# A change to a kernel

A Trainium2 kernel in raw Bass. Each change is traced through the code before it is run; then its result is given, and at the end why.

## The inputs

From the reference program:

~~~python
D_MODEL = 1024
BATCH = 1
SEQ = 256
DEPTH = 2
N_MIXERS = 2
MIX_WIDTH = D_MODEL
MEM_TOKENS = 256
MEM_HEADS = 4
MEM_WIDTH = MIX_WIDTH // 4
MEM_HEAD_DIM = MEM_WIDTH // MEM_HEADS
MAIN_WIDTH = MIX_WIDTH - MEM_WIDTH
ML_HEADS = 4
ML_HEAD_DIM = MAIN_WIDTH // ML_HEADS
ML_CHUNK = 64
CONV_WIDTH = 4
MLA_HEADS = 6
MLA_NOPE = 128
MLA_ROPE = 64
MLA_QK = MLA_NOPE + MLA_ROPE
MLA_V = MAIN_WIDTH // MLA_HEADS
Q_LORA = 384
KV_LORA = 128
ROPE_THETA = 10000.0
Q_BLOCK = 128
D_FF = 3584
N_EXPERTS = 8
TOP_K = 2
EPS = 1e-6
ML_IN = 4 * MAIN_WIDTH + 2 * ML_HEADS + MEM_WIDTH
MLA_IN = Q_LORA + KV_LORA + MLA_ROPE + MEM_WIDTH
kernel_name = "hybrid_mlstm_mla_memory_moe"
_drawn_inputs = setup_inputs
def setup_inputs(seed: int = 0) -> dict:
    key = jax.random.key(seed)
    ks = iter(jax.random.split(key, 48))
    f32 = jnp.float32
    nrm = lambda shape, fan_in: jax.random.normal(next(ks), shape, f32) * fan_in ** -0.5
    gain = lambda n: 1.0 + 0.02 * jax.random.normal(next(ks), (n,), f32)
    x = jax.random.normal(next(ks), (BATCH, SEQ, D_MODEL), f32)
    mem = jax.random.normal(next(ks), (BATCH, MEM_TOKENS, D_MODEL), f32)
    offset = jax.random.randint(next(ks), (BATCH, 1), 0, 1024, dtype=jnp.int32)
    positions = offset + jnp.arange(SEQ, dtype=jnp.int32)[None, :]
    return {
        "x": x, "mem": mem, "positions": positions,
        "mem_norm": gain(D_MODEL), "w_mem_kv": nrm((D_MODEL, 2 * MEM_WIDTH), D_MODEL),
        "ln_mix0": gain(D_MODEL), "w_in0": nrm((D_MODEL, ML_IN), D_MODEL),
        "conv_w0": nrm((CONV_WIDTH, 2 * MAIN_WIDTH), CONV_WIDTH),
        "b_i0": 0.1 * jax.random.normal(next(ks), (ML_HEADS,), f32),
        "b_f0": 3.0 + 0.1 * jax.random.normal(next(ks), (ML_HEADS,), f32),
        "h_norm0": gain(ML_HEAD_DIM), "mq_norm0": gain(MEM_HEAD_DIM), "mk_norm0": gain(MEM_HEAD_DIM),
        "w_out0": nrm((MIX_WIDTH, D_MODEL), MIX_WIDTH),
        "ln_ffn0": gain(D_MODEL), "w_gate0": nrm((D_MODEL, D_FF), D_MODEL),
        "w_up0": nrm((D_MODEL, D_FF), D_MODEL), "w_down0": nrm((D_FF, D_MODEL), D_FF),
        "ln_mix1": gain(D_MODEL), "w_in1": nrm((D_MODEL, MLA_IN), D_MODEL),
        "cq_norm1": gain(Q_LORA), "ckv_norm1": gain(KV_LORA),
        "w_uq1": nrm((Q_LORA, MLA_HEADS * MLA_QK), Q_LORA),
        "w_ukv1": nrm((KV_LORA, MLA_HEADS * (MLA_NOPE + MLA_V)), KV_LORA),
        "q_norm1": gain(MLA_QK), "k_norm1": gain(MLA_QK),
        "mq_norm1": gain(MEM_HEAD_DIM), "mk_norm1": gain(MEM_HEAD_DIM),
        "w_out1": nrm((MIX_WIDTH, D_MODEL), MIX_WIDTH),
        "ln_ffn1": gain(D_MODEL), "w_router1": nrm((D_MODEL, N_EXPERTS), D_MODEL),
        "we_gate1": nrm((N_EXPERTS, D_MODEL, D_FF), D_MODEL),
        "we_up1": nrm((N_EXPERTS, D_MODEL, D_FF), D_MODEL),
        "we_down1": nrm((N_EXPERTS, D_FF, D_MODEL), D_FF),
    }
def setup_inputs(seed=0):
    import zlib
    import numpy as np
    out = dict(_drawn_inputs(seed))
    spreads = {}
    factors = {'mem_norm': 3.296,
     'b_i0': 64.0,
     'mq_norm0': 8.0,
     'mk_norm0': 4.388,
     'ln_mix1': 3.004,
     'cq_norm1': 4.691,
     'ckv_norm1': 3.122,
     'q_norm1': 2.763,
     'k_norm1': 4.873,
     'mq_norm1': 8.0,
     'mk_norm1': 8.0,
     'ln_ffn1': 4.959}
    for name, (base, spread) in spreads.items():
        noise = np.random.default_rng([zlib.crc32(name.encode()), seed]).standard_normal(out[name].shape)
        drawn = base * np.exp(spread * noise) if base else spread * noise
        out[name] = __import__('jax').numpy.asarray(drawn.astype(out[name].dtype))
    for name, factor in factors.items():
        out[name] = (out[name] * factor).astype(out[name].dtype)
    return out
~~~

## The kernel

This version passes the check below. Parts that the changes do not touch are left out, as marked.

~~~python
from contextlib import ExitStack
import concourse.bass as bass
from concourse import mybir
F32 = mybir.dt.float32
F32R = mybir.dt.float32r
I32 = mybir.dt.int32
ALU = mybir.AluOpType
ACT = mybir.ActivationFunctionType
AX = mybir.AxisListType.X
P = 128
EPS = 1e-6
ROPE_THETA = 10000.0
# ... lines 13 to 19 left out
RAW_SLOTS = 6
# ... lines 21 to 31 left out
):
    _, S, D = x.shape
    TB = S // P
    KD = D // P
# ... lines 36 to 51 left out
    NE = w_router1.shape[1]
    FF = w_gate0.shape[1]
    FC = 512
    NF = FF // FC
    FB = FC // P
    NU_MAX = 3
    UNITS = NE + NU_MAX
    assert (S, D, MD, LD, AH, QL) == (256, 1024, 64, 192, 6, 384) and FF % FC == 0
    with ExitStack() as ctx:
        sem_of = {}
        def sem(name):
            if name not in sem_of:
                sem_of[name] = ctx.enter_context(nc.semaphore(name))
            return sem_of[name]
        def sb(name, shape, dt=F32, scope=ctx):
            return scope.enter_context(nc.sbuf_tensor(name, shape, dt))
        B = [ctx.enter_context(nc.psum_tensor(f"bank{i}", [P, 512], F32)) for i in range(8)]
# ... lines 69 to 74 left out
        xr = sb("xr", [P, TB, D])
        ident = sb("ident", [P, P])
        ones = sb("ones", [P, P])
        upto = sb("upto", [P, 2, P])
        before = sb("before", [P, P])
        negmask = sb("negmask", [P, 3, P])
# ... lines 81 to 86 stand in the diff
        convw = sb("convw", [P, TAPS * QKB])
        hnorm_bc = sb("hnorm_bc", [P, LD])
        qrope_bc = sb("qrope_bc", [P, ROPE])
        krope_bc = sb("krope_bc", [P, ROPE])
# ... lines 91 to 98 stand in the diff
        stat = sb("stat", [P, 5, 40])
        kmT = sb("kmT", [P, 2, S])
        vm = sb("vm", [P, TB, MEMW])
        small = sb("small", [P, 64])
        msmall = sb("msmall", [P, 4, TB * MH])
        rows, at = {}, 0
# ... lines 105 to 109 left out
        G = {name: a for name, (a, _) in rows.items()}
        y = xr
        qmT = sb("qmT", [P, 2, S])
        part = ExitStack()
# ... lines 114 to 125 left out
        part = ExitStack()
# ... lines 127 to 140 left out
        part = ExitStack()
        with part:
            aT_hi = sb("aT_hi", [P, FB, S], F32R, scope=part)
            aT_lo = sb("aT_lo", [P, FB, S], F32R, scope=part)
            silu_g = sb("silu_g", [P, FB * S], scope=part)
            act_f = sb("act_f", [P, FB * S], scope=part)
            ys_hi = sb("ys_hi", [P, D], F32R, scope=part)
# ... lines 148 to 167 stand in the diff
        x_rows = nc.dram_tensor("x_rows", [S + P, D], F32, kind="Internal").ap()
# ... lines 169 to 198 left out
        first, chunks = chunks, chunks_b
# ... lines 200 to 210 left out
        C_MOE = C_IN1 + len(chunks)
        sizes = {i: s for i, (s, _) in enumerate(first)} | {C_IN1 + i: s for i, (s, _) in enumerate(chunks)}
        straight = {i: v for i, (_, v) in enumerate(first)} | {C_IN1 + i: v for i, (_, v) in enumerate(chunks)}
        UP, DOWN = (KD // 2, FC), (2, D)
# ... lines 215 to 225 left out
        TERMS = ((0, 0), (0, 1), (1, 0))
        xT = (xT_hi, xT_lo)
        wS = (w_hi, w_lo)
        aT = (aT_hi, aT_lo)
        F = lambda ap: ap.bitcast(F32)
# ... lines 231 to 233 left out
        TILE_OUT0, TILE_IN1, TILE_OUT1 = 5, 7, 15
        tile_bank = lambda t, tb: B[4 + 2 * (t % 2) + tb]
        def copied(t):
            return t + 1 if t <= TILE_OUT0 else t
# ... lines 238 to 272 left out
                def step(c, f, last=None, more=more):
                    for w in (gate, up):
                        for j in range(2):
                            fetch(c, UP, w(j, f), more)
                            c += 1
                    if last is not None:
                        for j in range(2):
                            fetch(c, DOWN, down(j, last), more)
                            c += 1
# ... lines 282 to 317 left out
            sp.wait_ge(sem("units_known"), 1)
# ... lines 319 to 327 left out
        def _(pool):
            n = 0
            def step(ins):
                nonlocal n
                n += 1
                ins.then_inc(sem("pool_step"), 1)
# ... lines 334 to 349 left out
            pool.wait_ge(sem("pool_step"), n)
# ... lines 351 to 356 stand in the diff
            for j in range(HALF):
                freq = float(ROPE_THETA ** (-j / HALF))
                step(pool.memset(angle[:, 0, :, j:j + 1], freq))
# ... lines 360 to 367 stand in the diff
            for rows in (x_rows, h_rows):
                pool.dma_start(rows[S:S + P, :], y_out[:, :]).then_inc(sem("scattered"), 16)
            pool.wait_ge(sem("x_rows_here"), 16)
# ... lines 371 to 374 left out
            for u in range(NE - 1):
                pool.wait_ge(sem("slots_known"), u + 2)
                pool.wait_ge(sem("gather_psum"), 2 * u + 2)
                pool.indirect_dma_start(xg[:, :], None, x_rows,
                                        bass.IndirectOffsetOnAxis(ap=rows_next[:, 0:1], axis=0)).then_inc(
# ... lines 380 to 386 left out
            pool.dma_start(h[:, :, :], tokens(h_rows)).then_inc(sem("h_back"), 16)
        @block.tensor
        def _(pe):
            def mm(o, a, b, start, stop, **kw):
                return pe.matmul(o, a, b, start=start, stop=stop, skip_group_check=True, **kw)
            def transpose_rows(src, nk, bank0=0, normed=None, after=None):
                for t in range(TB):
                    if after is not None:
                        pe.wait_ge(sem(after[0]), after[1] + t + 1)
                    if normed is not None:
                        pe.wait_ge(sem("rows_normed"), normed + t + 1)
                    for k in range(0, nk, 2):
                        for kk in (k, k + 1):
                            last = pe.transpose(B[bank0 + k // 2][:, (kk - k) * S + t * P:(kk - k) * S + (t + 1) * P],
                                                src(t, kk), ident[:, :])
                        if t == TB - 1:
                            last.then_inc(sem("xT_psum"), 1)
            def keep_busy(n, bank):
                for _ in range(n):
                    pe.transpose(B[bank][:, 0:P], ident[:, :], ident[:, :])
# ... lines 407 to 431 left out
                            pe.wait_ge(sem("xT_ready"), ready + turn_order[ks[k0] // 2])
# ... lines 433 to 443 left out
                    pe.wait_ge(sem("tile_evacuated"), copied(t - 2))
# ... lines 445 to 448 left out
                pe.wait_ge(sem("tile_evacuated"), copied(t - 2))
# ... lines 450 to 467 left out
            pe.wait_ge(sem("xT_ready"), 2)
            columns(full(C_MEM, 512), 512, B[0:2], ready=0)
            pe.wait_ge(sem("xT_ready"), 6)
            proj(full(C_GM, 264), 264, ready=4)
            def gates_turned():
                pe.wait_ge(sem("tile_evacuated"), 1)
# ... lines 474 to 579 left out
            pe.wait_ge(sem("tile_evacuated"), 3)
# ... lines 581 to 592 left out
                        pe.wait_ge(sem("xT_ready"), ready + max(j + 1, 2))
# ... lines 594 to 647 left out
                pe.wait_ge(sem("tile_evacuated"), copied(TILE_IN1))
# ... lines 649 to 653 left out
            pe.wait_ge(sem("tile_evacuated"), copied(TILE_IN1 + 1))
# ... lines 655 to 664 left out
            pe.wait_ge(sem("tile_evacuated"), copied(TILE_IN1 + 7))
# ... lines 666 to 744 left out
            pe.wait_ge(sem("xT_ready"), 23)
            values(2)
            probs_turned(4)
# ... lines 748 to 786 stand in the diff
                pe.wait_ge(sem("turned"), u + 1)
                pe.wait_ge(sem("slots_known"), u + 1)
                turn(u + 1)
# ... lines 790 to 799 left out
            def e_in(c, which, more):
                for j in range(4):
                    pe.wait_ge(lo_ready, 2 * c + j + 1 + 2 * more)
                    w = [split_piece(x, c + j // 2, UP, j % 2) for x in wS]
                    for i in range(2):
                        k = 2 * j + i
                        for a, b in TERMS:
                            last = mm(B[which][:, :], xT[a][:, k, 0:P], w[b][:, i, :],
                                      start=(k == 0 and (a, b) == (0, 0)), stop=(k == KD - 1 and (a, b) == TERMS[-1]))
                    last.then_inc(piece_used, 1)
            def e_turn(n):
                pe.wait_ge(sem("eact_done"), n + 1)
# ... lines 812 to 825 left out
            def back(v):
                pe.wait_ge(sem("ys_ready"), 2 * v + 2)
                pe.wait_ge(sem("onehotT_ready"), v + 1)
                for t in range(TB):
                    for half in range(2):
                        if t:
                            pe.wait_ge(sem("h_added"), 4 * v + half + 1)
                        for n, ys in enumerate((ys_hi, ys_lo)):
# ... lines 834 to 844 stand in the diff
                def e_step(i, start):
                    c, m = C_MOE + 4, more + 6 * i
                    pe.wait_ge(sem("esilu_done"), n0 + i + 1)
# ... lines 848 to 864 left out
                    return
# ... lines 866 to 877 stand in the diff
            pe.wait_ge(sem("units_known"), 1)
# ... lines 879 to 884 stand in the diff
        def _(act):
            steps = [0]
            def step(ins):
                steps[0] += 1
                ins.then_inc(sem("act_step"), 1)
            def settle():
                act.wait_ge(sem("act_step"), steps[0])
            done = [0]
            def split_high(p, shape, more=0, lap=0):
# ... lines 894 to 898 left out
                act.activation(split_piece(w_hi, c, shape, half), raw_piece(c, shape, half), ACT.Copy).then_inc(hi_ready, 1)
# ... lines 900 to 903 left out
            def sumsq(rows_t, col, junk):
                return act.activation(junk, rows_t, ACT.Square, accum_out=stat[:, 0, col:col + 1])
            def norm_rows(halves_there):
                name, counts = halves_there
                for half in range(2):
                    for t in range(TB):
                        if half == 0:
                            act.wait_ge(sem(name), counts[t])
                        else:
                            rows_added[0] += 1
                            act.wait_ge(sem("rows_added"), rows_added[0])
                        r = slice(half * 512, (half + 1) * 512)
                        sumsq(h[:, t, r], 2 * t + half, xr[:, t, r]).then_inc(sem("sumsq_ready"), 1)
            rows_added = [0]
            def high_T(nk, base, gain, bank0=0, after=None, k0=0):
                for b in range(nk // 2):
                    act.wait_ge(sem("xT_psum"), base + b + 1)
                    if after is not None:
                        act.wait_ge(piece_used, after + b + 1)
                    for kk in range(2):
                        k = 2 * b + kk
                        ins = act.activation(xT_hi[:, k0 + k, :], B[bank0 + b][:, kk * S:(kk + 1) * S], ACT.Copy,
                                             scale=1.0 if gain is None else gains[:, gain + k:gain + k + 1])
                    ins.then_inc(sem("xT_hi_ready"), 1)
# ... lines 928 to 933 left out
                sumsq(mem_rows[t], t, flat3(xT_hi[:, :, :])[:, t * D:(t + 1) * D]).then_inc(sem("sumsq_ready"), 1)
            for t in range(TB):
                act.wait_ge(sem("x_here"), 16 * TB)
                sumsq(h[:, t, :], TB + t, xr[:, t, :]).then_inc(sem("sumsq_ready"), 1)
# ... lines 938 to 952 left out
            ins.then_inc(sem("tile_evacuated"), 1)
# ... lines 954 to 1006 left out
                ins.then_inc(sem("tile_evacuated"), 1)
# ... lines 1008 to 1011 left out
                ins.then_inc(sem("tile_evacuated"), 1)
# ... lines 1013 to 1040 left out
            norm_rows(("tile_evacuated", (copied(TILE_OUT0),) * TB))
# ... lines 1042 to 1088 left out
            ins.then_inc(sem("tile_evacuated"), 1)
            act.wait_ge(sem("tile_evacuated"), copied(TILE_IN1))
# ... lines 1091 to 1102 left out
            ins.then_inc(sem("tile_evacuated"), 1)
# ... lines 1104 to 1113 left out
                ins.then_inc(sem("tile_evacuated"), 1)
                act.wait_ge(sem("tile_evacuated"), copied(TILE_IN1 + 2 + t))
# ... lines 1116 to 1128 left out
                ins.then_inc(sem("tile_evacuated"), 1)
                act.wait_ge(sem("tile_evacuated"), copied(TILE_IN1 + 5 + t))
# ... lines 1131 to 1140 left out
            def turned(dst, src, n, **kw):
# ... lines 1142 to 1156 left out
            def probs_turned(hd):
                act.wait_ge(sem("pT_psum"), hd + 1)
                act.activation(pT[:, hd, :], B[4 + hd % 4][:, 0:384], ACT.Copy).then_inc(sem("pT_ready"), 1)
# ... lines 1160 to 1182 left out
            high_T(2, 24, None, bank0=3, k0=2)
            splits_to(2 * C_OUT1 + 5)
# ... lines 1185 to 1195 stand in the diff
                    for kk in range(4):
                        k = 4 * b + kk
                        ins = act.activation(xT_hi[:, k, 0:P], B[b][:, kk * P:(kk + 1) * P], ACT.Copy,
                                             scale=gains[:, G["ffn1"] + k:G["ffn1"] + k + 1])
                    ins.then_inc(sem("gather_hi"), 1)
            def e_silu(c, more, n):
# ... lines 1202 to 1215 stand in the diff
                    split_high(p0 + j, UP, more, lap)
                e_silu(C_MOE + 2, more, None)
                for j in (6, 7):
                    split_high(p0 + j, UP, more, lap)
                for j in range(8, 12):
                    split_high(p0 + j, UP, more, lap)
# ... lines 1222 to 1240 left out
                if last:
                    act.wait_ge(sem("rows_turned"), u - (NE - 1) + 1)
                    act.activation(onehotT[:, :], B[3][:, 0:S], ACT.Copy).then_inc(sem("onehotT_ready"), 1)
                act.wait_ge(piece_used, 2 * (C_MOE + FFN_CHUNKS + more))
                if not last:
                    act.wait_ge(sem("scattered"), 16 * u + 32)
                for half in range(2):
                    act.activation((ys_hi if last else y_out)[:, half * 512:(half + 1) * 512], B[4 + half][:, :], ACT.Copy,
                                   scale=gslot[:, 0:1]).then_inc(sem("ys_hi" if last else "y_scaled"), 1)
                if not last:
# ... lines 1251 to 1256 stand in the diff
            unit(NE - 1, last=True)
            act.wait_ge(sem("units_known"), 1)
            for j in range(NU_MAX):
                n_over = act.value_load(unit_i[0:1, 3:4], min_val=0, max_val=NU_MAX)
                with act.If(n_over > j):
                    for i in range(4):
                        split_high(2 * C_MOE + i, UP, FFN_CHUNKS * (NE + j), NF * (NE + j))
                    gathered(NE + j)
                    act.wait_ge(sem("ys_hi"), 2 * j + 2)
                    keep_gate(NE + j)
                    unit(NE + j, last=True)
        @block.vector
        def _(dve):
            steps = [0]
            def step(ins):
                steps[0] += 1
                ins.then_inc(sem("dve_step"), 1)
            def settle():
                dve.wait_ge(sem("dve_step"), steps[0])
            def chain(ins):
                step(ins)
                settle()
            done = [0]
            def split_low(p, shape, more=0):
                c, half = p // 2, p % 2
                dve.wait_ge(hi_ready, p + 1 + 2 * more)
                dve.tensor_tensor(split_piece(w_lo, c, shape, half), raw_piece(c, shape, half),
                                  F(split_piece(w_hi, c, shape, half)), ALU.subtract).then_inc(lo_ready, 1)
# ... lines 1285 to 1300 left out
            def norm_rows():
                sums[0] += 2 * TB
                dve.wait_ge(sem("sumsq_ready"), sums[0])
                chain(dve.tensor_reduce(stat[:, 3, 0:TB], stat[:, 0, 0:2 * TB].rearrange("p (t a) -> p t a", t=TB), AX, ALU.add))
                chain(dve.tensor_scalar(stat[:, 1, 0:TB], stat[:, 3, 0:TB], 1.0 / D, EPS, ALU.mult, ALU.add))
                rsqrt(TB)
                for t in range(TB):
                    dve.tensor_scalar(xr[:, t, :], h[:, t, :], stat[:, 4, t:t + 1], None, ALU.mult).then_inc(
                        sem("rows_normed"), 1)
            def low_T(nk, base, gain, bank0=0, k0=0):
                for b in range(nk // 2):
                    dve.wait_ge(sem("xT_hi_ready"), base + b + 1)
                    for kk in range(2):
                        k = 2 * b + kk
                        ins = dve.scalar_tensor_tensor(
                            out=xT_lo[:, k0 + k, :], in0=B[bank0 + b][:, kk * S:(kk + 1) * S],
                            scalar=1.0 if gain is None else gains[:, gain + k:gain + k + 1],
                            in1=F(xT_hi[:, k0 + k, :]), op0=ALU.mult, op1=ALU.subtract)
                    ins.then_inc(sem("xT_ready"), 1)
            for n in range(2):
                dve.wait_ge(sem("sumsq_ready"), TB * (n + 1))
                variance(TB, D, n * TB)
                rsqrt(TB, n * TB)
                for t in range(TB):
                    src, dst = (mem_rows[t], mem_rows[t]) if n == 0 else (h[:, t, :], xr[:, t, :])
                    dve.tensor_scalar(dst, src, stat[:, 4, n * TB + t:n * TB + t + 1], None, ALU.mult).then_inc(
                        sem("rows_normed"), 1)
# ... lines 1328 to 1343 left out
            dve.wait_ge(sem("tile_evacuated"), 1)
# ... lines 1345 to 1443 left out
                dve.wait_ge(sem("tile_evacuated"), 4 + t)
# ... lines 1445 to 1486 left out
            for i, shift in ((2, 0.0), (3, 0.25)):
# ... lines 1488 to 1494 left out
                                                   op0=ALU.mult, op1=ALU.add))
# ... lines 1496 to 1503 stand in the diff
                (g0, g1) = (qrope_bc[:, a * HALF:(a + 1) * HALF].unsqueeze(1).to_broadcast([P, TB, HALF]) for a in range(2))
# ... lines 1505 to 1509 left out
            def add_tile(t, c, half):
                for tb in range(TB):
# ... lines 1512 to 1518 left out
                    if half:
                        ins.then_inc(sem("rows_added"), 1)
                if not half:
                    ins.then_inc(sem("tile_evacuated"), 1)
# ... lines 1523 to 1580 left out
                        sem("rows_added" if half else "half_added"), 1)
# ... lines 1582 to 1584 left out
            dve.wait_ge(sem("sumsq_ready"), sums[0])
# ... lines 1586 to 1602 left out
            dve.wait_ge(sem("tile_evacuated"), copied(TILE_IN1 + 1))
# ... lines 1604 to 1633 left out
            dve.wait_ge(sem("tile_evacuated"), copied(TILE_IN1 + 4))
# ... lines 1635 to 1650 left out
            dve.wait_ge(sem("tile_evacuated"), copied(TILE_IN1 + 7))
# ... lines 1652 to 1703 left out
            low_T(2, 25, None, bank0=0, k0=4)
            splits_to(2 * (C_OUT1 + 3) + 1)
# ... lines 1706 to 1786 stand in the diff
                    for kk in range(4):
                        k = 4 * b + kk
                        ins = dve.scalar_tensor_tensor(
                            out=xT_lo[:, k, 0:P], in0=B[b][:, kk * P:(kk + 1) * P],
                            scalar=gains[:, G["ffn1"] + k:G["ffn1"] + k + 1], in1=F(xT_hi[:, k, 0:P]),
                            op0=ALU.mult, op1=ALU.subtract)
# ... lines 1793 to 1801 stand in the diff
                dve.scalar_tensor_tensor(out=rows_next[:, :], in0=token, scalar=-1.0, in1=no_token[:, :], op0=ALU.add,
                                         op1=ALU.add).then_inc(sem("slots_known"), 1)
            def scaled(u, v):
                dve.wait_ge(sem("turned"), u + 1)
                for half in range(2):
                    dve.wait_ge(sem("ys_hi"), 2 * v + half + 1)
                    dve.scalar_tensor_tensor(out=ys_lo[:, half * 512:(half + 1) * 512], in0=B[4 + half][:, :],
                                             scalar=gslot[:, 0:1], in1=F(ys_hi[:, half * 512:(half + 1) * 512]),
                                             op0=ALU.mult, op1=ALU.subtract).then_inc(sem("ys_ready"), 1)
# ... lines 1811 to 1816 left out
                                          h[:, t, half * 512:(half + 1) * 512], ALU.add).then_inc(sem("h_added"), 1)
# ... lines 1818 to 1824 stand in the diff
                                  F(aT_hi[:, :, 0:P]), ALU.subtract).then_inc(sem("eaT_ready"), 1)
            def unit(u, last=False):
                more, n0, p0 = FFN_CHUNKS * u, NF * u, 2 * C_MOE
# ... lines 1828 to 1856 left out
                for j in (0, 1):
                    split_low(p0 + 2 * FFN_CHUNKS + j, UP, more)
                gathered(u + 1)
# ... lines 1860 to 1870 stand in the diff
                with dve.If(n_over > j):
                    mark(NE + j)
# ... lines 1873 to 1905 left out
~~~

## The check

Each version is built for the chip and then run in the instruction-level simulator with its race detector on. The run must end, and the outputs must be finite and agree with the reference within bounds. A version can fail by a data race, a semaphore race, a deadlock, NaN or inf, wrong values, a read of memory that it has not written, or a refusal by the build. The simulator fills memory that was never written with NaN and refuses most reads of bytes that still belong to an earlier tile. The race detector takes semaphore waits and drains, with what follows from them, as order. Queue order serves between TensorE's matmuls and transposes, except in the row-tile case below; on another engine it does not order a compute instruction's write after an earlier compute instruction's read, whatever the distance. It also counts as data races, when nothing orders them, two engines on one PSUM bank and 32-partition quadrant, reads included; two matmuls from different row tiles of one tiling mode into one bank and quadrant; and two Pool instructions in which different Q7 cores both read or both write the same 16 partitions, the cores being counted from each operand's start partition. A wait on an engine's compute instruction covers its earlier compute instructions. Most reads of SBUF or PSUM bytes last written under another tensor's name are refused, padding included.

## Change 1, to the kernel above

~~~diff
--- before.py
+++ after.py
@@ -81,6 +81,7 @@
         iota = sb("iota", [P, P])
         row_no = sb("row_no", [P, TB + 1])
         earlier = sb("earlier", [P, NE, NE])
+        nth = sb("nth", [P, NU_MAX, NE])
         gain_rows = sb("gain_rows", [P, P])
         gains = sb("gains", [P, P])
         conv_rows = sb("conv_rows", [TAPS * QKB, P])
@@ -91,8 +92,7 @@
         gate_bias = sb("gate_bias", [LH, 2])
         pos_i = sb("pos_i", [P, TB], I32)
         w_router = sb("w_router", [P, KD, NE])
-        wr_hi = sb("wr_hi", [P, KD, NE], F32R)
-        wr_lo = sb("wr_lo", [P, KD, NE], F32R)
+        wr_gain = sb("wr_gain", [P, KD, NE])
         cos = sb("cos", [P, TB, HALF])
         sin = sb("sin", [P, TB, HALF])
         q_cs = sb("q_cs", [P, TB, 2, 2, HALF])
@@ -148,20 +148,21 @@
             ys_lo = sb("ys_lo", [P, D], F32R, scope=part)
             onehot = sb("onehot", [P, TB, P], F32R, scope=part)
             onehotT = sb("onehotT", [P, S], F32R, scope=part)
-            lgT = sb("lgT", [NE, S], scope=part)
             lg = sb("lg", [P, TB, NE], scope=part)
             rt = sb("rt", [P, 16, TB, NE], scope=part)
-            cmp = sb("cmp", [P, 3, TB, NE, NE], scope=part)
+            cmp = sb("cmp", [P, TB, NE, 2 * NE], scope=part)
             posc = sb("posc", [P, TB + 1, NE], scope=part)
             tab = sb("tab", [P, UNITS, 3, TB], scope=part)
-            cur = sb("cur", [P, 4, TB], scope=part)
-            over = sb("over", [P, 8, NE], scope=part)
+            cur = sb("cur", [P, 5, TB], scope=part)
+            over = sb("over", [P, 2, NE], scope=part)
+            sel = sb("sel", [P, NU_MAX, NE], scope=part)
             unit_f = sb("unit_f", [1, 4], scope=part)
             unit_i = sb("unit_i", [1, 4], I32, scope=part)
-            gslot = sb("gslot", [P, 1], scope=part)
+            gslot = sb("gslot", [P, 2], scope=part)
+            extra = sb("extra", [P, 3, NU_MAX, TB, NE], scope=part)
             xg = sb("xg", [P, D], scope=part)
             y_out = sb("y_out", [P, D], scope=part)
-            slot = sb("slot", [P, 2], scope=part)
+            slot = sb("slot", [P, 3], scope=part)
             no_token = sb("no_token", [P, 1], scope=part)
             rows_next = sb("rows_next", [P, 1], I32, scope=part)
             rows_now = sb("rows_now", [P, 1], I32, scope=part)
@@ -351,6 +352,8 @@
             step(pool.affine_select(out=negmask[:, 0:3:2, :], in_=negmask[:, 0:3:2, :], compare_op=ALU.is_ge,
                                     fill=NEG, base=0, pattern=[[0, 2], [-1, P]], channel_multiplier=1))
             fill(earlier[:, :, :], 1.0, [[1, NE], [-1, NE]], -1, 0, ALU.is_ge, 0.0)
+            for j in range(NU_MAX):
+                step(pool.memset(nth[:, j, :], float(j + 1)))
             fill(headsel[:, :, :], 0.0, [[-1, LH], [0, P]], 0, 1, ALU.not_equal, 1.0)
             step(pool.memset(vA[:, :, :, LD:LD + 2], 1.0))
             step(pool.memset(qk_in[:, :, :, 0:TAPS - 1], 0.0))
@@ -360,8 +363,8 @@
             pool.wait_ge(sem("pool_step"), n)
             pool.memset(small[:, 0:2], 0.0).then_inc(sem("consts_ready"), 1)
             tokens = lambda rows: rows[0:S, :].rearrange("(b p) d -> p b d", p=P)
-            pool.wait_ge(sem("rows_normed"), 8)
-            pool.dma_start(tokens(x_rows), xr[:, :, :]).then_inc(sem("x_rows_here"), 16)
+            pool.wait_ge(sem("rows_added"), 3 * TB)
+            pool.dma_start(tokens(x_rows), h[:, :, :]).then_inc(sem("x_rows_here"), 16)
             pool.dma_start(tokens(h_rows), h[:, :, :]).then_inc(sem("h_rows_here"), 16)
             pool.memset(y_out[:, :], 0.0).then_inc(sem("y_cleared"), 1)
             pool.wait_ge(sem("y_cleared"), 1)
@@ -748,39 +751,39 @@
             values(3)
             proj(full(C_OUT1, 512), 512, ready=22, between=last_heads, turn_order=(2, 3, 4, 1))
             proj(full(C_OUT1 + 2, 512), 512, rows_first=True)
-            transpose_rows(lambda t, k: h[:, t, k * P:(k + 1) * P], KD, after=("rows_added", 2 * TB))
-            wr = (wr_hi, wr_lo)
-            keep_busy(24, 6)
-            for k in range(KD):
-                if k % 2 == 0:
-                    pe.wait_ge(sem("xT_ready"), 26 + k // 2 + 1)
-                for a, b in TERMS:
-                    last = mm(B[4][0:NE, 0:S], wr[a][:, k, :], xT[b][:, k, :],
-                              k == 0 and (a, b) == (0, 0), k == KD - 1 and (a, b) == TERMS[-1])
-            last.then_inc(sem("logits_psum"), 1)
-            pe.wait_ge(sem("logits_copied"), 1)
+            hT = (act_f, silu_g)
             for t in range(TB):
-                last = pe.transpose(B[5][:, S + t * NE:S + (t + 1) * NE], lgT[:, t * P:(t + 1) * P], ident[0:NE, 0:NE])
-            last.then_inc(sem("logits_psum"), 1)
-            keep_busy(10, 6)
-            pe.wait_ge(sem("routed"), 1)
+                pe.wait_ge(sem("rows_added"), 2 * TB + t + 1)
+                for k in range(KD):
+                    last = pe.transpose(B[2 * t + k // 4][:, (k % 4) * P:(k % 4 + 1) * P], h[:, t, k * P:(k + 1) * P], ident[:, :])
+                    if k % 4 == 3:
+                        last.then_inc(sem("router_psum"), 1)
+            for t in range(TB):
+                pe.wait_ge(sem("router_first"), t + 1)
+                pe.wait_ge(sem("router_second"), t + 1)
+                for k in range(KD):
+                    last = mm(B[4 + t][:, 0:NE], hT[t][:, k * P:(k + 1) * P], wr_gain[:, k, :], k == 0, k == KD - 1)
+                last.then_inc(sem("logits_psum"), 1)
+            keep_busy(20, 6)
+            pe.wait_ge(sem("routed"), TB)
             mask = rt[:, 5]
             mm(B[5][:, 0:NE], before[:, :], mask[:, 0, :], True, True)
             mm(B[5][:, NE:2 * NE], ones[:, :], mask[:, 0, :], True, False)
             mm(B[5][:, NE:2 * NE], before[:, :], mask[:, 1, :], False, True)
             mm(B[5][:, 2 * NE:3 * NE], ones[:, :], mask[:, 0, :], True, False)
             mm(B[5][:, 2 * NE:3 * NE], ones[:, :], mask[:, 1, :], False, True).then_inc(sem("slots_psum"), 1)
-            def gather(u):
+            def gather(u, rows):
                 pe.wait_ge(sem("onehot_ready"), u + 1)
                 for k in range(KD):
                     for t in range(TB):
-                        last = mm(B[k // 4][:, (k % 4) * P:(k % 4 + 1) * P], xr[:, t, k * P:(k + 1) * P],
+                        last = mm(B[k // 4][:, (k % 4) * P:(k % 4 + 1) * P], rows[:, t, k * P:(k + 1) * P],
                                   F(onehot[:, t, :]), t == 0, t == TB - 1)
                     if k % 4 == 3:
                         last.then_inc(sem("gather_psum"), 1)
             def turn(u):
+                pe.wait_ge(sem("cur_ready"), u + 1)
                 for t in range(TB):
-                    last = mm(B[3][:, S:S + 2], F(onehot[:, t, :]), cur[:, 2:4, t], t == 0, t == TB - 1)
+                    last = mm(B[3][:, S:S + 3], F(onehot[:, t, :]), cur[:, 2:5, t], t == 0, t == TB - 1)
                 last.then_inc(sem("turn_psum"), 1)
             def turn_next(u):
                 pe.wait_ge(sem("onehot_ready"), u + 2)
@@ -834,11 +837,11 @@
                             last = mm(B[6 + half][:, :], onehotT[:, t * P:(t + 1) * P],
                                       ys[:, half * 512:(half + 1) * 512], n == 0, n == 1)
                         last.then_inc(sem("back_psum"), 1)
-            def start_unit(u):
-                gather(u)
-                turn(u)
+            def start_unit(u, first=False):
+                gather(u, h if first else xr)
                 pe.wait_ge(sem("gather_ready"), 2 * u + 2)
                 e_in(C_MOE, 0, FFN_CHUNKS * u)
+                turn(u)
             def unit(u, last=False):
                 more, n0 = FFN_CHUNKS * u, NF * u
                 e_in(C_MOE + 2, 1, more)
@@ -866,12 +869,8 @@
                 pe.wait_ge(sem("gather_ready"), 2 * u + 4)
                 e_in(C_MOE + FFN_CHUNKS, 0, more)
                 pe.wait_ge(sem("y_scaled"), 2 * u + 2)
-            keep_busy(12, 6)
-            gather(0)
-            turn(0)
-            keep_busy(22, 6)
-            pe.wait_ge(sem("gather_ready"), 2)
-            e_in(C_MOE, 0, 0)
+            keep_busy(6, 6)
+            start_unit(0, first=True)
             with pe.Fori(0, NE - 1) as u:
                 unit(u)
             unit(NE - 1, last=True)
@@ -879,6 +878,7 @@
             for j in range(NU_MAX):
                 n_over = pe.value_load(unit_i[0:1, 3:4], min_val=0, max_val=NU_MAX)
                 with pe.If(n_over > j):
+                    pe.wait_ge(sem("rows_kept"), TB)
                     start_unit(NE + j)
                     unit(NE + j, last=True)
         @block.scalar
@@ -1185,11 +1185,18 @@
             probs_turned(5)
             high_T(2, 25, None, bank0=0, k0=4)
             splits_to(2 * (C_MOE + 1) + 1)
-            norm_rows(("tile_evacuated", (copied(TILE_OUT1),) * TB))
-            high_T(KD, 26, G["ffn1"])
-            act.wait_ge(sem("top_diff"), 1)
-            act.activation(rt[:, 8, :, 0:1], rt[:, 7, :, 0:1], ACT.Exp).then_inc(sem("top_exp"), 1)
-            act.activation(small[:, 63:64], iota[:, 0:1], ACT.Silu)
+            act.wait_ge(sem("tile_evacuated"), copied(TILE_OUT1))
+            for t in range(TB):
+                sumsq(h[:, t, 0:512], 2 * t, xr[:, t, 0:512]).then_inc(sem("sumsq_ready"), 1)
+            for t in range(TB):
+                act.wait_ge(sem("router_psum"), 2 * t + 1)
+                act.activation((act_f, silu_g)[t][:, 0:512], B[2 * t][:, :], ACT.Copy).then_inc(sem("router_first"), 1)
+            for t in range(TB):
+                act.wait_ge(sem("rows_added"), 2 * TB + t + 1)
+                sumsq(h[:, t, 512:1024], 2 * t + 1, xr[:, t, 512:1024]).then_inc(sem("sumsq_ready"), 1)
+            act.wait_ge(sem("sumsq_ready"), 10 * TB)
+            for t in range(TB):
+                act.activation(xr[:, t, :], h[:, t, :], ACT.Copy).then_inc(sem("rows_kept"), 1)
             def gathered(u):
                 for b in range(2):
                     act.wait_ge(sem("gather_psum"), 2 * u + b + 1)
@@ -1202,14 +1209,14 @@
                 act.wait_ge(piece_used, 2 * (c + more))
                 if n is not None:
                     act.wait_ge(sem("eact_done"), n)
-                act.activation(silu_g[:, 0:FC], B[0][:, :], ACT.Silu).then_inc(sem("esilu_done"), 1)
+                act.activation(silu_g[:, 0:FC], B[0][:, :], ACT.Silu, scale=gslot[:, 1:2]).then_inc(sem("esilu_done"), 1)
             def e_high(n):
                 act.wait_ge(sem("eaT_psum"), n + 1)
                 act.activation(aT_hi[:, :, 0:P], B[2][:, :].rearrange("p (q s) -> p q s", q=FB), ACT.Copy).then_inc(
                     sem("eaT_hi"), 1)
             def keep_gate(u):
                 act.wait_ge(sem("slots_known"), u + 1)
-                act.activation(gslot[:, :], slot[:, 0:1], ACT.Copy).then_inc(sem("turned"), 1)
+                act.activation(gslot[:, :], slot[:, 0:2], ACT.Copy).then_inc(sem("turned"), 1)
             def unit(u, last=False):
                 more, lap, n0, p0 = FFN_CHUNKS * u, NF * u, NF * u, 2 * C_MOE
                 for j in (4, 5):
@@ -1251,6 +1258,9 @@
                     act.wait_ge(sem("y_scaled"), 2 * u + 2)
                     keep_gate(u + 1)
             gathered(0)
+            act.wait_ge(sem("top_diff"), 1)
+            act.activation(rt[:, 8, :, 0:1], rt[:, 7, :, 0:1], ACT.Exp).then_inc(sem("top_exp"), 1)
+            act.activation(small[:, 63:64], iota[:, 0:1], ACT.Silu)
             keep_gate(0)
             with act.Fori(0, NE - 1) as u:
                 unit(u)
@@ -1496,8 +1506,8 @@
                 if shift:
                     chain(dve.tensor_scalar(angle[:, i], angle[:, i], HALF_PI, None, ALU.add))
                 chain(dve.tensor_scalar(angle[:, i], angle[:, i], PI_BOUND, -PI_BOUND, ALU.min, ALU.max))
-            chain(dve.tensor_copy(wr_hi[:, :, :], w_router[:, :, :]))
-            dve.tensor_tensor(wr_lo[:, :, :], w_router[:, :, :], F(wr_hi[:, :, :]), ALU.subtract).then_inc(
+            dve.tensor_tensor(wr_gain[:, :, :], w_router[:, :, :],
+                              gains[:, G["ffn1"]:G["ffn1"] + KD].unsqueeze(2).to_broadcast([P, KD, NE]), ALU.mult).then_inc(
                 sem("angles_ready"), 1)
             def rope_tables():
                 dve.wait_ge(sem("rope_ready"), 2)
@@ -1706,81 +1716,90 @@
             add_tile(TILE_OUT1, C_OUT1, 0)
             splits_to(2 * (C_MOE + 1) + 1)
             add_tile(TILE_OUT1 + 1, C_OUT1 + 2, 1)
+            for t in range(TB):
+                dve.wait_ge(sem("router_psum"), 2 * t + 2)
+                dve.tensor_copy((act_f, silu_g)[t][:, 512:1024], B[2 * t + 1][:, :]).then_inc(sem("router_second"), 1)
+            def route(t):
+                dve.wait_ge(sem("logits_psum"), t + 1)
+                chain(dve.tensor_copy(lg[:, t, :], B[4 + t][:, 0:NE]))
+                own = lg[:, t, :].unsqueeze(2).to_broadcast([P, NE, NE])
+                other = lg[:, t, :].unsqueeze(1).to_broadcast([P, NE, NE])
+                above, equal = cmp[:, t, :, 0:NE], cmp[:, t, :, NE:2 * NE]
+                step(dve.tensor_tensor(equal, other, own, ALU.is_equal))
+                step(dve.tensor_tensor(above, other, own, ALU.is_gt))
+                settle()
+                chain(dve.tensor_tensor(equal, equal, earlier[:, :, :], ALU.mult))
+                chain(dve.tensor_reduce(rt[:, 0, t, :], cmp[:, t], AX, ALU.add))
+                dve.tensor_scalar(rt[:, 5, t, :], rt[:, 0, t, :], 1.5, None, ALU.is_lt).then_inc(sem("routed"), 1)
+            for t in range(TB):
+                route(t)
+            step(dve.tensor_scalar(rt[:, 1], rt[:, 0], 0.0, None, ALU.is_equal))
+            step(dve.tensor_scalar(rt[:, 2], rt[:, 0], 1.0, None, ALU.is_equal))
+            settle()
+            dve.wait_ge(sem("routed"), TB)
+            dve.wait_ge(sem("slots_psum"), 1)
+            chain(dve.tensor_copy(posc[:, :, :].rearrange("p t e -> p (t e)"), B[5][:, 0:3 * NE]))
+            for t in range(TB):
+                ins = dve.tensor_scalar(onehot[:, t, :], iota[:, :], posc[:, t, 0:1], rt[:, 5, t, 0:1],
+                                        ALU.is_equal, ALU.mult)
+            ins.then_inc(sem("onehot_ready"), 1)
+            step(dve.tensor_tensor(rt[:, 3], rt[:, 1], lg[:, :, :], ALU.mult))
+            step(dve.tensor_tensor(rt[:, 4], rt[:, 2], lg[:, :, :], ALU.mult))
             sums[0] += 2 * TB
             dve.wait_ge(sem("sumsq_ready"), sums[0])
             chain(dve.tensor_reduce(stat[:, 3, 36:36 + TB], stat[:, 0, 0:2 * TB].rearrange("p (t a) -> p t a", t=TB), AX,
                                     ALU.add))
             chain(dve.tensor_scalar(stat[:, 1, 36:36 + TB], stat[:, 3, 36:36 + TB], 1.0 / D, EPS, ALU.mult, ALU.add))
             rsqrt(TB, 36)
-            low_T(KD, 26, G["ffn1"])
-            for t in range(TB):
-                dve.tensor_scalar(xr[:, t, :], h[:, t, :], stat[:, 4, 36 + t:37 + t], None, ALU.mult).then_inc(
-                    sem("rows_normed"), 1)
-            dve.wait_ge(sem("logits_psum"), 1)
-            dve.tensor_copy(lgT[:, :], B[4][0:NE, 0:S]).then_inc(sem("logits_copied"), 1)
-            dve.wait_ge(sem("logits_psum"), 2)
-            for t in range(TB):
-                step(dve.tensor_scalar(lg[:, t, :], B[5][:, S + t * NE:S + (t + 1) * NE], stat[:, 4, 36 + t:37 + t], None,
-                                       ALU.mult))
-            settle()
-            for t in range(TB):
-                own = lg[:, t, :].unsqueeze(2).to_broadcast([P, NE, NE])
-                other = lg[:, t, :].unsqueeze(1).to_broadcast([P, NE, NE])
-                step(dve.tensor_tensor(cmp[:, 0, t], other, own, ALU.is_gt))
-                step(dve.tensor_tensor(cmp[:, 1, t], other, own, ALU.is_equal))
-            settle()
-            for t in range(TB):
-                step(dve.tensor_tensor(cmp[:, 1, t], cmp[:, 1, t], earlier[:, :, :], ALU.mult))
-            settle()
-            chain(dve.tensor_tensor(cmp[:, 2], cmp[:, 0], cmp[:, 1], ALU.add))
-            chain(dve.tensor_reduce(rt[:, 0], cmp[:, 2], AX, ALU.add))
-            step(dve.tensor_scalar(rt[:, 1], rt[:, 0], 0.0, None, ALU.is_equal))
-            step(dve.tensor_scalar(rt[:, 2], rt[:, 0], 1.0, None, ALU.is_equal))
-            settle()
-            step(dve.tensor_tensor(rt[:, 3], rt[:, 1], lg[:, :, :], ALU.mult))
-            step(dve.tensor_tensor(rt[:, 4], rt[:, 2], lg[:, :, :], ALU.mult))
-            dve.tensor_tensor(rt[:, 5], rt[:, 1], rt[:, 2], ALU.add).then_inc(sem("routed"), 1)
-            settle()
+            scale = stat[:, 4, 36:36 + TB]
+            step(dve.tensor_copy(cur[:, 3, :], scale))
+            step(dve.tensor_copy(cur[:, 4, :], row_no[:, 0:TB]))
             chain(dve.tensor_tensor(rt[:, 6], rt[:, 4], rt[:, 3], ALU.subtract))
-            dve.tensor_reduce(rt[:, 7, :, 0], rt[:, 6], AX, ALU.add).then_inc(sem("top_diff"), 1)
-            dve.wait_ge(sem("top_exp"), 1)
-            chain(dve.tensor_scalar(rt[:, 9, :, 0:1], rt[:, 8, :, 0:1], 1.0, None, ALU.add))
-            chain(dve.reciprocal(rt[:, 9, :, 0:1], rt[:, 9, :, 0:1]))
-            chain(dve.tensor_tensor(rt[:, 10, :, 0:1], rt[:, 8, :, 0:1], rt[:, 9, :, 0:1], ALU.mult))
-            for t in range(TB):
-                step(dve.tensor_scalar(rt[:, 11, t, :], rt[:, 1, t, :], rt[:, 9, t, 0:1], None, ALU.mult))
-            settle()
-            for t in range(TB):
-                step(dve.scalar_tensor_tensor(out=rt[:, 12, t, :], in0=rt[:, 2, t, :], scalar=rt[:, 10, t, 0:1],
-                                              in1=rt[:, 11, t, :], op0=ALU.mult, op1=ALU.add))
-            dve.wait_ge(sem("slots_psum"), 1)
-            chain(dve.tensor_copy(posc[:, :, :].rearrange("p t e -> p (t e)"), B[5][:, 0:3 * NE]))
-            for n, src in enumerate((posc[:, 0:TB, :], rt[:, 5], rt[:, 12])):
-                step(dve.tensor_copy(tab[:, 0:NE, n, :].rearrange("p e t -> p t e"), src))
-            chain(dve.tensor_copy(cur[:, 3, :], row_no[:, 0:TB]))
+            chain(dve.tensor_reduce(rt[:, 7, :, 1], rt[:, 6], AX, ALU.add))
+            dve.tensor_tensor(rt[:, 7, :, 0], rt[:, 7, :, 1], scale, ALU.mult).then_inc(sem("top_diff"), 1)
+            def gate_weights():
+                dve.wait_ge(sem("top_exp"), 1)
+                chain(dve.tensor_scalar(rt[:, 9, :, 0:1], rt[:, 8, :, 0:1], 1.0, None, ALU.add))
+                chain(dve.reciprocal(rt[:, 9, :, 0:1], rt[:, 9, :, 0:1]))
+                chain(dve.tensor_tensor(rt[:, 10, :, 0:1], rt[:, 8, :, 0:1], rt[:, 9, :, 0:1], ALU.mult))
+                for t in range(TB):
+                    step(dve.tensor_scalar(rt[:, 11, t, :], rt[:, 1, t, :], rt[:, 9, t, 0:1], None, ALU.mult))
+                settle()
+                for t in range(TB):
+                    step(dve.scalar_tensor_tensor(out=rt[:, 12, t, :], in0=rt[:, 2, t, :], scalar=rt[:, 10, t, 0:1],
+                                                  in1=rt[:, 11, t, :], op0=ALU.mult, op1=ALU.add))
+                settle()
+                for n, src in enumerate((posc[:, 0:TB, :], rt[:, 5], rt[:, 12])):
+                    step(dve.tensor_copy(tab[:, 0:NE, n, :].rearrange("p e t -> p t e"), src))
+                settle()
+                current(0)
+            def current(u):
+                dve.tensor_copy(cur[:, 0:3, :].unsqueeze(1), tab[:, bass.ds(u, 1), :, :]).then_inc(sem("cur_ready"), 1)
             def mark(u):
-                dve.tensor_copy(cur[:, 0:3, :].unsqueeze(1), tab[:, bass.ds(u, 1), :, :]).then_inc(sem("cur_ready"), 1)
+                current(u)
                 dve.wait_ge(sem("cur_ready"), u + 1)
                 for t in range(TB):
                     ins = dve.tensor_scalar(onehot[:, t, :], iota[:, :], cur[:, 0, t:t + 1], cur[:, 1, t:t + 1],
                                             ALU.is_equal, ALU.mult)
                 ins.then_inc(sem("onehot_ready"), 1)
-            settle()
-            mark(0)
-            chain(dve.tensor_scalar(over[:, 0, :], posc[:, TB, :], float(P), None, ALU.is_gt))
-            chain(dve.tensor_tensor_scan(over[:, 1, :], ones[:, 0:NE], over[:, 0, :], 0.0, ALU.mult, ALU.add))
-            step(dve.tensor_scalar(rt[:, 13], posc[:, 0:TB, :], -float(P), None, ALU.add))
-            step(dve.tensor_copy(unit_f[:, 3:4], over[0:1, 1, NE - 1:NE]))
-            for j in range(NU_MAX):
-                chain(dve.tensor_scalar(over[:, 2, :], over[:, 1, :], float(j + 1), None, ALU.is_equal))
-                chain(dve.tensor_tensor(over[:, 2, :], over[:, 2, :], over[:, 0, :], ALU.mult))
-                sel = over[:, 2, :].unsqueeze(1).to_broadcast([P, TB, NE])
+            def extra_units():
+                chain(dve.tensor_scalar(over[:, 0, :], posc[:, TB, :], float(P), None, ALU.is_gt))
+                step(dve.tensor_scalar(rt[:, 13], posc[:, 0:TB, :], -float(P), None, ALU.add))
+                chain(dve.tensor_tensor_scan(over[:, 1, :], ones[:, 0:NE], over[:, 0, :], 0.0, ALU.mult, ALU.add))
+                step(dve.tensor_copy(unit_f[:, 3:4], over[0:1, 1, NE - 1:NE]))
+                per_unit = lambda ap: ap.unsqueeze(1).to_broadcast([P, NU_MAX, NE])
+                chain(dve.tensor_tensor(sel[:, :, :], nth[:, :, :], per_unit(over[:, 1, :]), ALU.is_equal))
+                chain(dve.tensor_tensor(sel[:, :, :], sel[:, :, :], per_unit(over[:, 0, :]), ALU.mult))
                 for n, src in enumerate((rt[:, 13], rt[:, 5], rt[:, 12])):
-                    chain(dve.tensor_tensor(rt[:, 14], src, sel, ALU.mult))
-                    chain(dve.tensor_reduce(tab[:, NE + j, n, :], rt[:, 14], AX, ALU.add))
-                chain(dve.tensor_tensor(over[:, 3, :], over[:, 2, :], iota[:, 0:NE], ALU.mult))
-                chain(dve.tensor_reduce(unit_f[:, j:j + 1], over[0:1, 3, :], AX, ALU.add))
-            dve.tensor_copy(unit_i[:, :], unit_f[:, :]).then_inc(sem("units_known"), 1)
+                    for t in range(TB):
+                        step(dve.tensor_tensor(extra[:, n, :, t, :], per_unit(src[:, t, :]), sel[:, :, :], ALU.mult))
+                settle()
+                for n in range(3):
+                    step(dve.tensor_reduce(tab[:, NE:NE + NU_MAX, n, :], extra[:, n], AX, ALU.add))
+                settle()
+                chain(dve.tensor_tensor(extra[:, 0, :, 0, :], sel[:, :, :], per_unit(iota[:, 0:NE]), ALU.mult))
+                chain(dve.tensor_reduce(unit_f[:, 0:NU_MAX], extra[0:1, 0, :, 0, :], AX, ALU.add))
+                dve.tensor_copy(unit_i[:, :], unit_f[:, :]).then_inc(sem("units_known"), 1)
             def gathered(u):
                 for b in range(2):
                     dve.wait_ge(sem("gather_hi"), 2 * u + b + 1)
@@ -1793,9 +1812,9 @@
                     ins.then_inc(sem("gather_ready"), 1)
             def slots(u):
                 dve.wait_ge(sem("turn_psum"), u + 1)
-                dve.tensor_copy(slot[:, :], B[3][:, S:S + 2]).then_inc(sem("slot_copied"), 1)
+                dve.tensor_copy(slot[:, :], B[3][:, S:S + 3]).then_inc(sem("slot_copied"), 1)
                 dve.wait_ge(sem("slot_copied"), u + 1)
-                token = slot[:, 1:2]
+                token = slot[:, 2:3]
                 dve.tensor_scalar(no_token[:, :], token, 0.0, row_no[:, TB:TB + 1], ALU.is_equal, ALU.mult).then_inc(
                     sem("no_token_ready"), 1)
                 dve.wait_ge(sem("no_token_ready"), u + 1)
@@ -1818,7 +1837,8 @@
             def e_product(c, more, n):
                 dve.wait_ge(sem("esilu_done"), n + 1)
                 dve.wait_ge(piece_used, 2 * (c + more))
-                dve.tensor_tensor(act_f[:, 0:FC], B[1][:, :], silu_g[:, 0:FC], ALU.mult).then_inc(sem("eact_done"), 1)
+                dve.scalar_tensor_tensor(out=act_f[:, 0:FC], in0=B[1][:, :], scalar=gslot[:, 1:2], in1=silu_g[:, 0:FC],
+                                         op0=ALU.mult, op1=ALU.mult).then_inc(sem("eact_done"), 1)
             def e_low(n):
                 dve.wait_ge(sem("eaT_hi"), n + 1)
                 dve.tensor_tensor(aT_lo[:, :, 0:P], B[2][:, :].rearrange("p (q s) -> p q s", q=FB),
@@ -1860,11 +1880,13 @@
                 for j in range(2, 6):
                     split_low(p0 + 2 * FFN_CHUNKS + j, UP, more)
             gathered(0)
+            gate_weights()
+            split_low(2 * C_MOE + 4, UP)
             slots(0)
-            for j in (4, 5):
-                split_low(2 * C_MOE + j, UP)
+            split_low(2 * C_MOE + 5, UP)
             with dve.Fori(0, NE - 1) as u:
                 unit(u)
+            extra_units()
             unit(NE - 1, last=True)
             for j in range(NU_MAX):
                 n_over = dve.value_load(unit_i[0:1, 3:4], min_val=0, max_val=NU_MAX)
~~~

### Trace

1. The diff, in its order.
- New SBUF `nth`; `wr_gain` replaces `wr_hi`/`wr_lo`.
- Scratch: `cmp`, `over` reshaped; `cur` 5 rows; `gslot` 2 columns; `slot` 3; `sel`, `extra` new; `lgT` gone.
- Pool fills `nth`; `x_rows` is stored from `h` after `rows_added` 3*TB.
- PE: fp32 router through `act_f`/`silu_g`, banks 0-5; `gather` takes its rows; `turn` waits `cur_ready` and writes three columns; `start_unit` puts `turn` after `e_in`; extra units wait `rows_kept`.
- ACT: ffn1 sums, router copies and the copy of `h` to `xr`; `e_silu` takes `scale=gslot[:, 1:2]`; `keep_gate` copies two columns; Exp moves after `gathered(0)`.
- DVE: `wr_gain`, `route`, `gate_weights`, `current`, `extra_units`, token index 2, and `e_product` scaled by `gslot[:, 1:2]`.

2. Space. `cmp` falls from 384 to 256 floats per partition and `over` from 64 to 16; `lgT` (256 floats) leaves. `extra` is 3*3*2*8=144 floats, `sel` 24, `nth` 24. The two 64-float router splits become one. The sum shrinks.

3. Pool. `rows_added` is raised TB times per second-half add; the third `norm_rows` call used to expect 2*TB+1 and 2*TB+2, so 6 is its end. `h` is complete when the DMA reads it. Closed by `pool.wait_ge(sem("rows_added"), 3 * TB)`.

4. PE router. Are banks 0-5 free? For t=0, k=0..3 goes to B[0] and 4..7 to B[1]; t=1 uses B[2], B[3]. ACT reads B[0], B[2] after `router_psum` 1 and 3; DVE reads B[1], B[3] after 2 and 4. Those counts match one increment per four transposes. Logits go to B[4], B[5], which the last output tile (t=16) used; `router_second` comes on DVE after both `add_tile` calls, so the wait covers its PSUM reads. `hT` columns 0:512 come from ACT and 512:1024 from DVE, under the names `act_f` and `silu_g`, and both counters are waited for. `wr_gain` is covered by DVE's later `router_second`.

5. Ranking. `route(0)` copies B[4] to `lg`, chains, compares, multiplies `equal` by `earlier`, and reduces 16 entries per expert: above plus earlier equals. Rank below 1.5 selects two. `routed` reaches 2 only after DVE has read B[5], so the slot matmuls into B[5] are ordered. `onehot` uses posc and the mask of expert 0, both settled, with `routed` waited for. This agrees with the old mark(0).

6. Does ACT's `act.wait_ge(sem("sumsq_ready"), 10 * TB)` get its 20? Visible are 2*TB at the start, 2*TB per `norm_rows` call (the old third call's `rows_added` base implies two earlier), and 2*TB here: 8*TB. Any further increments would be in left-out lines of the MLA input. The deciding lines are left out, so the count stays open.

7. `turn(0)`: `cur[:, 3]` gets the scale and `cur[:, 4]` the row number; `current(0)` then raises `cur_ready` to 1, and `turn` waits for 1. Output columns are gate, scale, token; `slots` uses `slot[:, 2:3]`, `keep_gate` copies `slot[:, 0:2]`. `current(u)` writes only 0:3, so rows 3 and 4 persist. Consistent.

8. Could the moved Exp deadlock? ACT `gathered(0)` needs only PE's gather, which needs `onehot_ready` 1, issued before the scale work. DVE raises `top_diff` before `gathered(0)`, and reads `top_exp` after it. PE's `turn(0)` waits `cur_ready` after `e_in`, which needs `gather_ready` and early splits. No cycle appears.

9. `gslot` as scale: who orders its write before its new read? Writer: `act.activation(gslot[:, :], slot[:, 0:2], ACT.Copy).then_inc(sem("turned"), 1)`. Reader for u=0 on the same engine: two `split_high` calls (j = 4, 5), then `e_silu(C_MOE + 2, more, None)`. With n=None, `e_silu` waits only `piece_used` 2*(C_MOE+2). That value is reached when PE finishes `e_in(C_MOE, 0, 0)`, and `start_unit` now issues `turn(u)` after that. `slots(0)` needs `turn_psum`, and `keep_gate(0)` needs `slots_known` 1. So the awaited increment comes before the `gslot` write and says nothing about its completion.

10. Can anything between supply the order? PE's `unit(0)` opens with `e_in(C_MOE + 2, ...)`, which needs the pieces ACT is splitting, so its next `piece_used` cannot be what `split_high` of pieces 4 and 5 awaits. The printed waits on `turned` are PE's `turn_next`, inside the unit, and DVE's `scaled`. The body of `split_high` is partly left out, but its raw and slot waits have no printed link to `turned`. `act_step`/`settle` do not count this instruction, which raises `turned` instead.

11. Does ACT's queue order serve? The Trainium skill's VectorE page measures a ScalarE accumulator output read stale as the next operation's `scale` without a semaphore, while one intervening DVE operation removed the DVE case; two splits intervene here, so the silicon may be right. But between compute instructions the check accepts waits and drains as order, and grants queue order only to TensorE's matmuls and transposes, except in the row-tile case. The old read of `gslot`, at `y_scaled`, came after the `piece_used` of the unit's last down chunk, behind PE's `pe.wait_ge(sem("turned"), u + 1)`; the new read is earlier than that cover.

12. Middle trip, u=3: `keep_gate(3)` ends unit 2; the first `e_silu` awaits `e_in` of chunk C_MOE for unit 3, which PE issues as `e_in(C_MOE + FFN_CHUNKS, 0, more)` before waiting `y_scaled`, so that increment says nothing about the completion of that write. The extra units, NE+j, repeat the first trip. DVE's read in `e_product` is covered by `esilu_done`, which ACT raises after `keep_gate`.

13. Remaining places. `extra_units` settles before `mark(NE+j)` reads `tab`; `extra` is filled for all n, t before the reductions. `xr` for the extra units is covered by `rows_kept` TB. `act_f` and `silu_g` are rewritten only after the router matmuls: `e_silu` follows `piece_used`, issued later by PE.

14. Forecast: the riskiest new access is ACT reading `gslot[:, 1:2]` after its own `keep_gate` write, and no printed wait on `turned` stands between. It holds on every schedule, from unit 0. The open count in step 6 ranks below it. A data race is expected; the residual doubt is whether the detector grants this read-after-write on ACT or a left-out wait covers it.

Verdict before the run: it fails with a data race (chance of passing: 24 in 100).

### Result

The version deadlocked.

~~~text
DeadlockException: Deadlock detected!
simulate(): machine quiescent with 30 timeline(s) still parked — deadlock:
  core 0 I-3380: parked on SemWait { wait: SyncWait { sync_type: semaphore, id: 181, ant_name: Some("gather_ready"), wait_mode: sem_ge_imm, wait_value: Some(2), wait_reg: None }, receive_overhead_ns: 12 }
  core 0 I-5912: parked on SemWait { wait: SyncWait { sync_type: semaphore, id: 195, ant_name: Some("sumsq_ready"), wait_mode: sem_ge_imm, wait_value: Some(20), wait_reg: None }, receive_overhead_ns: 8 }
  core 0 I-789: parked on SemWait { wait: SyncWait { sync_type: semaphore, id: 125, ant_name: Some("slots_known"), wait_mode: sem_ge_imm, wait_value: Some(1), wait_reg: None }, receive_overhead_ns: 35 }
[cut]
~~~

## Trying a fix

PE waits at `gather_ready` 2 in `start_unit(0)`. To get there it needed both router copies and `onehot_ready`, so every printed ACT sum has been issued. ACT then stays at `sumsq_ready` 20, its own 10*TB: printed increments give 4 + 4 + 4 + 4 = 16, and left-out ones are too few. `gathered(0)` never runs, hence `gather_ready` and `slots_known` stay low. The repair must order the copies into `xr` after the sums that write it; `top_diff` follows DVE's own counted wait. Two further printed slips need mending. `split_low(2 * C_MOE + 4, UP)` stands before `slots(0)`, yet ACT splits that piece only after `keep_gate(0)`, which waits `slots_known` 1: another deadlock. Steps 9 to 12 name the unwaited read of `gslot`, cured by `turned`.

~~~diff
--- before.py
+++ after.py
@@ -1195,5 +1195,5 @@
                 act.wait_ge(sem("rows_added"), 2 * TB + t + 1)
                 sumsq(h[:, t, 512:1024], 2 * t + 1, xr[:, t, 512:1024]).then_inc(sem("sumsq_ready"), 1)
-            act.wait_ge(sem("sumsq_ready"), 10 * TB)
+            act.wait_ge(sem("top_diff"), 1)
             for t in range(TB):
                 act.activation(xr[:, t, :], h[:, t, :], ACT.Copy).then_inc(sem("rows_kept"), 1)
@@ -1222,4 +1222,5 @@
                 for j in (4, 5):
                     split_high(p0 + j, UP, more, lap)
+                act.wait_ge(sem("turned"), u + 1)
                 e_silu(C_MOE + 2, more, None)
                 for j in (6, 7):
@@ -1882,6 +1883,6 @@
             gathered(0)
             gate_weights()
+            slots(0)
             split_low(2 * C_MOE + 4, UP)
-            slots(0)
             split_low(2 * C_MOE + 5, UP)
             with dve.Fori(0, NE - 1) as u:
~~~

DVE reaches `top_diff` without `rows_kept` or `gathered(0)`, so the new wait closes no cycle, and its `sums[0]` wait covers the sums. `slots(0)` needs only `turn(0)`, whose `e_in` uses pieces already split. ACT itself raises `turned` to u + 1 before each unit, so that wait always ends. No count or space changes. The main risk is a race or a further cycle in left-out lines that the early stop hid. Chance of passing: 73 in 100.

The patched version passed the check.

The run confirms that the three hunks together end and give right values; none was tested alone, and the patched version was not run on a chip. It cures the fault but adds more order than needed: ACT's copies into `xr`, and `gathered(0)` behind them, now wait for DVE's ranking and scale work. By the printed code, moving the copies below the `top_diff` wait that follows `gathered(0)` should also serve; that was not run.

"printed increments give 4 + 4 + 4 + 4 = 16" is wrong: one early `norm_rows` call is printed, and the other is inferred. That `e_in` "uses pieces already split" rests on left-out `splits_to` lines.

## Why change 1 failed

The deciding rule is a threshold above every increment. The Trainium skill's page on hangs lists unsatisfiable semaphore waits as a cause, so a chip would hang too. Before the change ACT had no such wait: its third `norm_rows` used `xr` as junk, and DVE overwrote `xr` only after its own counted wait.

The second rule is that two in-order queues must not each hold back what the other awaits. `slots(0)` used to stand before both splits.

The trace in hindsight. Step 6 reached the right line, counted 8 * TB against 10 * TB, and then left the mismatch open. The forecast ranked it below a race although a short count stops ACT on every schedule. The `rows_added` base fixes the number of earlier `norm_rows` calls at two, and no other printed line raises `sumsq_ready`; that accounts for 16. DVE also has a printed wait at `sums[0]` outside `norm_rows`, after left-out lines, so a few more increments may stand there; the run shows only that the total stays below 20.

Step 8's "No cycle appears" is false. It followed the Exp but not the moved split.

Step 9's race on `gslot` could not be met first. No run shows it: the failing version stops earlier. The patched version waits for `turned` before `e_silu`, so its pass does not tell whether the race would have been reported without that wait.

To carry over. When a change adds a wait with an absolute count, or moves a split ahead of a step that another engine waits for, total the increments up to that point and follow both queues across the move; a count that falls short is a hang on every schedule.
